# A change to a kernel

A Trainium2 kernel in Tile. Each change is traced through the code before it is run; then its result is given, and at the end why.

## The inputs

From the reference program:

~~~python
D_MODEL = 1024
BATCH = 1
SEQ = 256
DEPTH = 4
CTX_LEN = 256
GRID_W = 64
N_MIXERS = 3
EPS = 1e-6
A_HEADS = 8
A_DK = 64
A_DV = 128
A_QK = A_HEADS * A_DK
A_V = A_HEADS * A_DV
A_IN = 2 * A_QK + 2 * A_V + 4 * A_HEADS
A_CHUNK = 128
A_CONV = 3
A_FORGET_BIAS = 3.0
B_HEADS = 4
B_DK = D_MODEL // 2 // B_HEADS
B_DV = D_MODEL // B_HEADS
B_QK = B_HEADS * B_DK
B_V = B_HEADS * B_DV
B_RANK = 16
B_TAU = 16.0
B_IN = 2 * B_QK + 2 * B_V + 2 * B_RANK
B_CHUNK = 64
C_HEADS = 16
C_DH = D_MODEL // C_HEADS
C_WIN_ROWS = 8
C_WIN_COLS = 16
C_QBLOCK = 16
C_KSPAN = C_QBLOCK + C_WIN_COLS
FFN_DIM = 2816
FFN_CONV = 3
N_A = (DEPTH + 2) // 3
N_B = (DEPTH + 1) // 3
N_C = DEPTH // 3
kernel_name = "hybrid_mlstm_gla_natten_dit"
_drawn_inputs = setup_inputs
def setup_inputs(seed: int = 0) -> dict:
    key = jax.random.key(seed)
    ks = jax.random.split(key, 32)
    D = D_MODEL
    nrm = lambda k, shape, s: jax.random.normal(k, shape, jnp.float32) * s
    forget_off = jnp.tile(jnp.repeat(jnp.array([0.0, A_FORGET_BIAS], jnp.float32), A_HEADS), 2)
    return {
        "x": nrm(ks[0], (BATCH, SEQ, D), 1.0),
        "c": nrm(ks[1], (BATCH, D), 1.0),
        "ctx": nrm(ks[2], (BATCH, CTX_LEN, D), 1.0),
        "c_ctx": nrm(ks[3], (D,), 1.0),
        "w_ada": nrm(ks[4], (DEPTH, D, 6 * D), 0.5 * D ** -0.5),
        "b_ada": nrm(ks[5], (DEPTH, 6 * D), 0.02),
        "norm_mix": 1.0 + nrm(ks[6], (DEPTH, D), 0.02),
        "norm_ffn": 1.0 + nrm(ks[7], (DEPTH, D), 0.02),
        "w_up": nrm(ks[8], (DEPTH, D, 2 * FFN_DIM), D ** -0.5),
        "ffn_conv_w": nrm(ks[9], (DEPTH, FFN_CONV, 2 * FFN_DIM), FFN_CONV ** -0.5),
        "ffn_conv_b": nrm(ks[10], (DEPTH, 2 * FFN_DIM), 0.02),
        "w_down": nrm(ks[11], (DEPTH, FFN_DIM, D), FFN_DIM ** -0.5),
        "a_w_in": nrm(ks[12], (N_A, D, A_IN), D ** -0.5),
        "a_b_gate": nrm(ks[13], (N_A, 4 * A_HEADS), 0.1) + forget_off,
        "a_conv_w": nrm(ks[14], (N_A, A_CONV, 2 * A_QK), A_CONV ** -0.5),
        "a_conv_b": nrm(ks[15], (N_A, 2 * A_QK), 0.02),
        "a_w_out": nrm(ks[16], (N_A, A_V, D), A_V ** -0.5),
        "b_w_in": nrm(ks[17], (N_B, D, B_IN), D ** -0.5),
        "b_w_a2": nrm(ks[18], (N_B, 2, B_RANK, B_QK), B_RANK ** -0.5),
        "b_b_a": nrm(ks[19], (N_B, 2, B_QK), 0.1),
        "b_norm": 1.0 + nrm(ks[20], (N_B, B_DV), 0.02),
        "b_w_out": nrm(ks[21], (N_B, B_V, D), B_V ** -0.5),
        "c_w_in": nrm(ks[22], (N_C, D, 3 * D), D ** -0.5),
        "c_rpb": nrm(ks[23], (N_C, C_HEADS, 2 * C_WIN_ROWS - 1, 2 * C_WIN_COLS - 1), 0.1),
        "c_w_out": nrm(ks[24], (N_C, D, D), D ** -0.5),
        "norm_final": 1.0 + nrm(ks[25], (D,), 0.02),
    }
def setup_inputs(seed=0):
    import zlib
    import numpy as np
    out = dict(_drawn_inputs(seed))
    spreads = {}
    factors = {'norm_mix': 3.85,
     'norm_ffn': 4.448,
     'ffn_conv_b': 4.699,
     'a_conv_b': 10.843,
     'b_b_a': 5.017,
     'b_norm': 8.0,
     'c_rpb': 36.396,
     'norm_final': 8.069}
    for name, (base, spread) in spreads.items():
        noise = np.random.default_rng([zlib.crc32(name.encode()), seed]).standard_normal(out[name].shape)
        drawn = base * np.exp(spread * noise) if base else spread * noise
        out[name] = __import__('jax').numpy.asarray(drawn.astype(out[name].dtype))
    for name, factor in factors.items():
        out[name] = (out[name] * factor).astype(out[name].dtype)
    return out
~~~

## The kernel

This version passes the check below. Parts that the changes do not touch are left out, as marked.

~~~python
import math
from contextlib import ExitStack
import concourse.bass as bass
import concourse.tile as tile
from concourse import mybir
from concourse.masks import make_identity
from concourse._compat import with_exitstack
F32 = mybir.dt.float32
F32R = mybir.dt.float32r
U8 = mybir.dt.uint8
AF = mybir.ActivationFunctionType
ALU = mybir.AluOpType
AX = mybir.AxisListType
PSUM = bass.MemoryType.PSUM
P = 128
D = 1024
KT = D // P
SEG = 256
T = 2 * SEG
DEPTH = 4
EPS = 1e-6
FF = 2816
FT = FF // P
GROUPS = [(0, 7), (7, 14), (14, 22)]
NEG = -1e30
LEVELS = [1, 2, 4, 8, 16, 32, 64]
RATE = 1.3
# ... lines 28 to 39 stand in the diff
         {2: 896, 3: 1024}, {3: 1152}]
OFF_B = [{0: 0, 2: 128, 3: 256}, {j: 384 + 128 * j for j in range(4)},
         {2: 896}, {2: 1024, 3: 1152}]
DW = 1280
class Stream:
    def __init__(self, nc):
        self.nc = nc
        self.rings = {}
        self.slots = []
        self.raws = []
        self.raws_open = False
        self.events = []
        self.later = []
        self.phase = None
    def add(self, fn, *units):
        self.events.append((fn, units, self.phase))
# ... lines 56 to 65 left out
    def plan(self):
        self.units = [u + (ph,) for _, us, ph in self.events for u in us]
        self.ring = ["w" if u[0] in "wnpac" else u[0] for u in self.units]
        self.order = {}
        for u, r in enumerate(self.ring):
            self.order.setdefault(r, []).append(u)
# ... lines 72 to 75 left out
        self.held = {}
# ... lines 77 to 81 left out
    def load(self):
        while True:
            best = None
            for r, us in self.order.items():
# ... lines 86 to 90 left out
                elif r in self.rings and (self.budget > 0 if self.raws_open else us[p] < self.order["w"][0]):
                    ok = p < self.rings[r][0] or self.taken[us[p - self.rings[r][0]]]
# ... lines 93 to 101 left out
            src = self.units[u][1]
# ... lines 103 to 107 left out
            else:
                self.budget -= 1
                self.raw[u] = t = self.rings[r][1]()
            self.nc.sync.dma_start(t[:, 0:src.shape[1]], src)
            self.when[u] = self.event
    def pump(self):
        nc = self.nc
        self.load()
        tiles = self.order["w"]
        while self.nsp < len(tiles):
            u = tiles[self.nsp]
            kind, src, _ = self.units[u]
# ... lines 120 to 125 left out
            m = src.shape[1]
            r, rslot = self.raw[u]
            hi_on, lo_on = self.engines(kind, self.nsp, self.units[u][2])
            if hi_on == "act":
                nc.scalar.activation(hi[:, 0:m], r[:, 0:m], AF.Identity)
            else:
                nc.gpsimd.tensor_scalar(hi[:, 0:m], r[:, 0:m], 1.0, 0.0, ALU.mult, ALU.add)
# ... lines 133 to 135 left out
            self.raws.append(rslot)
            self.nsp += 1
            self.load()
    def free(self, *ws):
        for w in ws:
            u = w[2]
            if u in self.held:
                self.slots.append(self.held.pop(u))
# ... lines 144 to 146 left out
        self.slots = [s for s in self.slots if s[1] != phase]
        self.raws = [s for s in self.raws if s[1] != phase]
    def run(self):
        self.plan()
        done = 0
        for fn, us, _ in self.events:
# ... lines 153 to 158 left out
            later, self.later = self.later, []
            fn(*args)
            for f in later:
                f()
            for u in mine:
                self.taken[u] = True
                self.raw[u] = self.split[u] = None
                if u in self.held:
                    self.slots.append(self.held.pop(u))
            done += len(us)
@with_exitstack
def backbone(ctx, tc, a, probe=None, depth=DEPTH):
    nc = tc.nc
    V, S, G, PE = nc.vector, nc.scalar, nc.gpsimd, nc.tensor
    cp = ctx.enter_context(tc.tile_pool(name="const", bufs=1))
    wraw = ctx.enter_context(tc.tile_pool(name="wraw", bufs=1))
    wsp = ctx.enter_context(tc.tile_pool(name="wsp", bufs=1))
    act = ctx.enter_context(tc.tile_pool(name="act", bufs=1))
    tmp = ctx.enter_context(tc.tile_pool(name="tmp", bufs=1))
    psp = ctx.enter_context(tc.tile_pool(name="psp", bufs=1, space=PSUM))
    def psum(tag, name):
        return psp.tile([P, 512], F32, tag=tag, name=name, bufs={"mm": 2, "s": 3, "av": 3}[tag])
    st = Stream(nc)
    def add_slots(pool, n, phase):
        for k in range(n):
            def make(k=k):
                return [pool.tile([P, 1024], F32R, tag=f"w{part}{k}", name="w" + part) for part in ("hi", "lo")]
            st.slots.append((make, phase))
    add_slots(wsp, 4, None)
    def add_raws(pool, n, phase):
        for k in range(n):
            st.raws.append((lambda k=k: pool.tile([P, 1024], F32, tag=f"raw{k}", name="raw"), phase))
    def open_weights():
        add_raws(wraw, 3, None)
# ... lines 193 to 199 stand in the diff
    V.memset(ones, 1.0)
    onesr = ones[:, 0:1].to_broadcast([P, SEG])
    epsc = cp.tile([P, 1], F32, name="epsc")
    V.memset(epsc, EPS)
    def load(name, shape, dt=F32):
        t = cp.tile([P] + list(shape), dt, name=name)
        return t
    x = act.tile([P, KT, T], F32, name="x")
    st32 = load("st32", [KT, 32])
    V.memset(st32, 0.0)
    nc.sync.dma_start(st32[:, :, 0:2], a["s"])
    for kt in range(0, KT, 2):
        nc.scalar.dma_start(x[:, kt:kt + 2, :], a["x"][:, kt:kt + 2, :])
    S.activation(st32[:, :, 0:2], st32[:, :, 0:2], AF.Silu)
    small = {}
    for nm, shp in (("b_ada", [DEPTH, 48]), ("gn", [2 * DEPTH + 1, KT]), ("selq", [8]),
                    ("acw", [2, 8, 4]), ("abg", [2]),
                    ("bba", [8]), ("bnorm", [2])):
        small[nm] = load("c_" + nm, shp)
    def load_small(names):
        for nm in names:
            nc.scalar.dma_start(small[nm], a[nm])
    msk = cp.tile([P, 7, P], U8, name="gmsk")
    gmf = []
    mods = [None] * DEPTH
    amul = [None] * DEPTH
    def mcol(i, m, v, kt):
# ... lines 227 to 237 stand in the diff
                          start=(kt == 0), stop=(kt == KT - 1), skip_group_check=True)
# ... lines 239 to 269 stand in the diff
        for idx, (kw, tl) in enumerate(kts):
            wh = hi[:, kw * P:kw * P + P]
            wl = lo[:, kw * P:kw * P + P]
            PE.matmul(ps, wh, tl[:, 0, cols], start=(start and idx == 0), stop=False, skip_group_check=True)
            PE.matmul(ps, wl, tl[:, 0, cols], start=False, stop=False, skip_group_check=True)
            PE.matmul(ps, wh, tl[:, 1, cols], start=False, stop=(stop and idx == n - 1),
                      skip_group_check=True)
    def dense2(psa, psb, wa, wb, cols, kts):
        for kt in kts:
            dense(psa, wa, cols, [kt], kt[0] == 0, kt[0] == KT - 1)
            dense(psb, wb, cols, [kt], kt[0] == 0, kt[0] == KT - 1)
    h = [None] * KT
    y = {}
    def htiles():
        return [(k, h[k]) for k in range(KT)]
# ... lines 285 to 289 left out
    def square(ot, seg, first, last, later=None):
        src = x[:, ot, SEGS[seg]]
        if first:
            sqacc[seg] = tmp.tile([P, SEG], F32, tag="sqacc", name="sqacc", bufs=2)
            S.activation(sqacc[seg], src, AF.Square)
            return
        t = tmp.tile([P, SEG], F32, tag="ns", name="sq", bufs=5)
        S.activation(t, src, AF.Square)
        if last:
            sqlast[seg] = t
        elif later is not None:
            later.append(lambda: V.tensor_tensor(sqacc[seg], sqacc[seg], t, ALU.add))
        else:
            (V if ot > 5 else G).tensor_tensor(sqacc[seg], sqacc[seg], t, ALU.add)
# ... lines 304 to 306 left out
    def norm_pe(seg):
        if early[seg]:
            return
        nps[seg] = psum("av", "nps")
        PE.matmul(nps[seg][:, 0:SEG], ones, sqacc[seg], start=True, stop=False)
        PE.matmul(nps[seg][:, 0:SEG], ones, sqlast[seg], start=False, stop=True)
    def rsqrt(r, t, b, ps, scale):
        S.activation(t, ps, AF.Ln, bias=epsc, scale=scale)
        V.tensor_scalar(b, ps, scale, EPS, ALU.mult, ALU.add)
        S.activation(r, t, AF.Exp, scale=-0.5)
        V.tensor_tensor(t, r, r, ALU.mult)
        V.scalar_tensor_tensor(t, t, -0.5, b, ALU.mult, ALU.mult)
        V.scalar_tensor_tensor(r, t, 1.5, r, ALU.add, ALU.mult)
    def ln_tables():
        S.preload_act_table_set("natural_log_exp_and_others")
    def norm_rs(seg):
# ... lines 323 to 325 left out
        t = tmp.tile([P, SEG], F32, tag="ns", name="rln", bufs=5)
        b = tmp.tile([P, SEG], F32, tag="ns", name="rms", bufs=5)
        rstd[seg] = tmp.tile([P, SEG], F32, tag="rstd", name="rstd", bufs=2)
        rsqrt(rstd[seg], t, b, nps[seg][:, 0:SEG], 1.0 / D)
    def norm_ew(i, w, seg, fresh, mid=None):
        norm_rs(seg)
        sh = 0 if w == 0 else 3
        us = [None] * KT
        for kt in range(KT + 1):
            if kt < KT:
                if fresh:
                    h[kt] = act.tile([P, 2, T], F32R, tag="h", name="h", bufs=KT)
                u = us[kt] = tmp.tile([P, SEG], F32, tag="ns", name="nu", bufs=5)
                V.scalar_tensor_tensor(u, x[:, kt, SEGS[seg]], amul[i][:, w, seg, kt:kt + 1], rstd[seg],
                                       ALU.mult, ALU.mult)
                S.activation(h[kt][:, 0, SEGS[seg]], u, AF.Identity, bias=mcol(i, sh, seg, kt))
            if kt > 0:
                k = kt - 1
                V.scalar_tensor_tensor(h[k][:, 1, SEGS[seg]], us[k], mcol(i, sh, seg, k),
                                       h[k][:, 0, SEGS[seg]].bitcast(F32), ALU.add, ALU.subtract)
            if mid and kt in mid:
                mid[kt]()
    def xupd(i, m, ot, seg, ps, first=False, last=False, sq=True, later=None):
        V.scalar_tensor_tensor(x[:, ot, SEGS[seg]], ps, mcol(i, m, seg, ot), x[:, ot, SEGS[seg]],
                               ALU.mult, ALU.add)
        if sq:
            square(ot, seg, first, last, later)
    def out_units(i, m, src, tiles_of, sq, segs, boundary, more=None, rate=1):
        cols = ALL if len(segs) == 2 else SEGS[1]
        n = T if len(segs) == 2 else SEG
        def upd(ot, ps, c0):
            for sgi, sg in enumerate(segs):
                xupd(i, m, ot, sg, ps[:, c0 + sgi * SEG:c0 + sgi * SEG + SEG],
                     first=(ot == 0), last=(ot == KT - 1), sq=sq)
        def pair0(w0, w1):
            p0, p1 = psum("mm", "o0"), psum("mm", "o1")
# ... lines 362 to 368 left out
        def quad0(*ws):
            ps = []
            for o2 in (0, 2):
                for ot, k in ((0, 0), (0, 2), (1, 0), (1, 2), (0, 4), (1, 4)):
                    ot += o2
                    if k == 0:
                        ps.append(psum("s" if o2 else "mm", "o"))
# ... lines 376 to 385 left out
        st.add(quad0 if more else pair0, *[(wk, src[ot]) for ot in range(first)])
        def one(ot):
            def body(w):
                p = psum("mm", "o")
                dense(p[:, 0:n], w, cols, tiles_of(), True, True)
                upd(ot, p, 0)
            return body
        end = KT - 2 if boundary else KT
        for ot in range(first, end):
            st.add(one(ot), (wk, src[ot]))
        if boundary:
            bk = "c" if len(segs) == 2 else wk
            st.add(boundary, (bk, src[6]), (bk, src[7]))
    def boundary(i, m, tiles_of, ni, nw, segs):
        def body(w6, w7):
            kts = tiles_of()
            if len(segs) == 2:
                c = psum("mm", "bc")
                dense(c[:, 0:SEG], w6, SEGS[0], kts, True, True)
                dense(c[:, SEG:T], w7, SEGS[0], kts, True, True)
                xupd(i, m, 6, 0, c[:, 0:SEG])
                xupd(i, m, 7, 0, c[:, SEG:T], last=True)
                ln_tables()
                l = psum("mm", "bl")
                dense(l[:, 0:SEG], w6, SEGS[1], kts, True, True)
                norm_pe(0)
                dense(l[:, SEG:T], w7, SEGS[1], kts, True, True)
                adds = []
                def latents():
                    xupd(i, m, 6, 1, l[:, 0:SEG], later=adds)
                    xupd(i, m, 7, 1, l[:, SEG:T], last=True)
                norm_ew(ni, nw, 0, True, {3: latents, 5: lambda: adds[0]()})
                st.free(w6, w7)
            else:
                for ot, w in ((6, w6), (7, w7)):
                    p = psum("mm", "bo")
                    dense(p[:, 0:SEG], w, SEGS[1], kts, True, True)
                    xupd(i, m, ot, 1, p[:, 0:SEG], last=(ot == 7))
                ln_tables()
                norm_pe(1)
                if ni is not None:
                    norm_ew(ni, nw, 1, True)
        return body
    def first_tiles(i, w, tiles, segs):
# ... lines 430 to 432 left out
        def body(*ws):
            kts = htiles()
            def one(t, seg, tag, mid=None):
                p = psum(tag, "fr")[:, 0:SEG]
                dense(p, ws[t], SEGS[seg], kts[0:4], True, False)
                if mid:
                    mid()
                dense(p, ws[t], SEGS[seg], kts[4:], False, True)
                return p
            if len(segs) == 2:
                ca, cb = psum("mm", "fa")[:, 0:SEG], psum("s", "fb")[:, 0:SEG]
                out = [(0, ca), (1, cb)]
                dense2(ca, cb, ws[0], ws[1], SEGS[0], kts)
                for t, tag in ((2, "mm"), (3, "s")):
                    if 0 in need[t]:
                        out.append((t, one(t, 0, tag, (lambda: norm_pe(1)) if t == 2 else None)))
                norm_ew(i, w, 1, False)
                for t, p in out:
                    evs[t](p, 0)
            la, lb = psum("s", "fa")[:, 0:SEG], psum("av", "fb")[:, 0:SEG]
            dense2(la, lb, ws[0], ws[1], SEGS[1], kts)
            st.free(ws[0], ws[1])
            evs[0](la, 1)
            evs[1](lb, 1)
            for t in range(2, n):
                p = one(t, 1, ("s", "av")[t - 2])
                st.free(ws[t])
                evs[t](p, 1)
        st.add(body, *[("p" if t > 1 and len(segs) == 2 else "w", tiles[t][0]) for t in range(n)])
    def split_out(dst, src_f32, cols):
        S.activation(dst[:, 0, cols], src_f32, AF.Identity)
        V.tensor_tensor(dst[:, 1, cols], src_f32, dst[:, 0, cols].bitcast(F32), ALU.subtract)
    def conv3(dst, ps, cw, seg):
        S.activation(dst, ps, AF.Identity, bias=cw[:, 3:4], scale=cw[:, 1:2])
        V.scalar_tensor_tensor(dst[:, :, 1:SEG], ps[:, :, 0:SEG - 1], cw[:, 0:1], dst[:, :, 1:SEG],
                               ALU.mult, ALU.add)
        V.scalar_tensor_tensor(dst[:, :, 0:SEG - 1], ps[:, :, 1:SEG], cw[:, 2:3], dst[:, :, 0:SEG - 1],
                               ALU.mult, ALU.add)
    def seg3(ap):
        return ap.rearrange("p (s t) -> p s t", t=SEG)
    def ffn(i, segs, nxt):
# ... lines 474 to 487 left out
        def flush(n=2):
            while pend and n:
                pend.pop(0)()
                n -= 1
        def evac(k, which, ps, cs):
            w = ps.shape[1]
            if which == 0:
                ub["a"] = tmp.tile([P, T], F32, tag="ua", name="ua", bufs=2)[:, 0:w]
# ... lines 496 to 498 left out
            ua, ug = ub["a"], tmp.tile([P, T], F32, tag="ug", name="ug", bufs=2)[:, 0:w]
# ... lines 500 to 504 left out
            def product():
                V.tensor_tensor(ua, ua, ug, ALU.mult)
                S.activation(y[k][:, 0, cs], ua, AF.Identity)
            def low():
                V.tensor_tensor(y[k][:, 1, cs], ua, y[k][:, 0, cs].bitcast(F32), ALU.subtract)
            pend.extend([product, low])
            if k >= npair:
                flush()
        def ev(k, which):
            return lambda ps, seg: evac(k, which, ps, SEGS[seg])
        st.phase = "ffn%d" % i
        es = ExitStack()
        def open_pool():
            pool = es.enter_context(tc.tile_pool(name=f"ff{i}", bufs=1))
# ... lines 519 to 524 stand in the diff
                nc.sync.dma_start(mf, a["gmask"])
                gmf.append(mf)
        def close_pool():
            st.drop("ffn%d" % i)
            es.close()
        st.add(open_pool)
        first_tiles(i, 1, [(a["w_up"][i, t], ev(t // 2, t % 2), segs) for t in range(2 * npair)], segs)
        def pair(k):
            def bodya(wa):
                pa = psum("mm", "pa")
                dense(pa[:, 0:n], wa, cols, htiles(), True, True)
                evac(k, 0, pa[:, 0:n], cols)
            def bodyg(wg):
                pg = psum("s", "pg")
# ... lines 539 to 544 left out
        k = npair
        for g, (g0, g1) in enumerate(GROUPS):
            upto = min(g1 + 1, FT)
            while k < upto:
                pair(k)
                if i == 0 and k == 6:
                    st.add(mask_to_bytes)
                k += 1
            def tiles(g0=g0, g1=g1):
                flush()
                return [(t - g0, y[t]) for t in range(g0, g1)]
            lastg = g == len(GROUPS) - 1
            out_units(i, 5, [a["w_down"][g][i, ot] for ot in range(KT)], tiles, lastg, segs,
# ... lines 558 to 569 stand in the diff
        st.phase = None
    def mask_to_bytes():
        V.tensor_copy(msk.rearrange("p l j -> p (l j)"), gmf[0])
    def v_events(src, ngroups, put, more=None, per=0):
        for g in range(ngroups):
            stt = {}
            for kp in range(4):
                def body(w, g=g, kp=kp, stt=stt):
                    hi, lo = w[0:2]
                    if kp == 0:
                        stt["ps"] = [psum("av", "v0"), psum("av", "v1"), psum("mm", "v2"), psum("mm", "v3")]
                    for c in range(4):
                        ps = stt["ps"][c]
                        cs = slice(128 * c, 128 * c + 128)
                        for k2 in range(2):
                            kt = 2 * kp + k2
                            wh, wl = hi[:, 512 * k2:512 * k2 + 512], lo[:, 512 * k2:512 * k2 + 512]
                            PE.matmul(ps, h[kt][:, 0, cs], wh, start=(kt == 0), stop=False)
                            PE.matmul(ps, h[kt][:, 0, cs], wl, start=False, stop=False)
                            PE.matmul(ps, h[kt][:, 1, cs], wh, start=False, stop=(kt == KT - 1))
                        if kp == 3:
                            put(g, c, ps)
                        if more and c % 2:
                            more(per)
                st.add(body, ("w", src[g, kp]))
    def halves(u, evac, tag="mm", cols=ALL, n=T):
        s = {}
        def b0(w):
            s["w"] = w
            s["p"] = psum(tag, "hf")
# ... lines 600 to 604 left out
    def stepper(steps):
        it = iter(steps)
        acc = [0.0]
        def more(k):
            acc[0] += k
            while acc[0] > 0:
# ... lines 611 to 616 left out
                acc[0] -= f
        return more
    def interleave(dense_units, more, per):
        for b0, b1, u in dense_units:
            def body(w, b0=b0, b1=b1):
                b0(w)
                more(per)
                b1(w)
                more(per)
            st.add(body, ("w", u))
    def mlstm(i, j, last):
# ... lines 628 to 634 left out
        acw = small["acw"]
        def start():
# ... lines 637 to 639 left out
            G.memset(mp["v"][:, :, :, 128:130], 2.0)
# ... lines 641 to 650 left out
        def ev_gate(ps, seg):
            bg = small["abg"][:, j:j + 1]
            S.activation(mp["F"][:, SEGS[seg]], ps[0:64], AF.Identity, bias=bg[0:64])
            S.activation(mp["I"][:, SEGS[seg]], ps[64:128], AF.Identity, bias=bg[64:128])
        def qk_evac(dst, tix):
            def f(ps, cs):
                z = tmp.tile([P, T], F32, tag="ua", name="z", bufs=2)
                t = tmp.tile([P, T], F32, tag="ug", name="zt", bufs=2)
# ... lines 659 to 661 left out
                V.scalar_tensor_tensor(dst[:, cs], t[:, 0:w], 1.0, z[:, 0:w], ALU.add, ALU.mult)
# ... lines 663 to 667 left out
        def gates():
            p = mp["p"]
            F, I = mp["F"], mp["I"]
            t0 = tmp.tile([P, T], F32, tag="ua", name="gt0", bufs=2)
            t1 = tmp.tile([P, T], F32, tag="ug", name="gt1", bufs=2)
            S.preload_act_table_set("natural_log_exp_and_others")
            S.activation(t0[0:64], F, AF.Abs)
            S.activation(t0[0:64], t0[0:64], AF.Exp, scale=-1.0)
# ... lines 676 to 678 left out
            for sg in range(2):
                a0 = sg * SEG
                V.tensor_tensor_scan(g[0:32, a0:a0 + SEG], onesr[0:32], F[0:32, a0:a0 + SEG], 0.0,
                                     ALU.mult, ALU.add)
                rv = slice(a0 + SEG - 1, a0 - 1 if a0 else None, -1)
                V.tensor_tensor_scan(g[32:64, rv], onesr[32:64], F[32:64, rv], 0.0, ALU.mult, ALU.add)
# ... lines 685 to 704 left out
        def gates2():
            p = mp["p"]
            I, m = mp.pop("gate")
            pt = psum("s", "gT")
            for c in range(4):
                PE.transpose(pt[:, 128 * c:128 * c + 64], I[:, 128 * c:128 * c + 128], ident[0:64, 0:64])
                PE.transpose(pt[:, 128 * c + 64:128 * c + 128], m[:, 128 * c:128 * c + 128], ident[0:64, 0:64])
            aT = p.tile([P, 4, 64], F32, name="aT")
            em = p.tile([P, 4, 64], F32, name="em")
            pv = pt.rearrange("p (c r) -> p c r", r=128)
            V.tensor_copy(aT, pv[:, :, 0:64])
            S.activation(em, pv[:, :, 64:128], AF.Exp, scale=-1.0)
            V.tensor_scalar(em, em, 2.0, None, ALU.mult)
# ... lines 718 to 725 left out
        def ev_o0(ps, seg):
            if seg == 0:
                mp["o"][0] = mp["p"].tile([P, T], F32, tag="osg", name="osg", bufs=3)
            S.activation(mp["o"][0][:, SEGS[seg]], ps, AF.Tanh, scale=0.5)
# ... lines 730 to 736 left out
        def put_v(g, c, ps):
            dst = mp["v"][:, c, 4 * g:4 * g + 4, 0:128]
            src = ps.rearrange("p (h d) -> p h d", d=128)
            (S.copy if c % 2 else V.tensor_copy)(dst, src)
# ... lines 741 to 749 left out
        def o_unit(hd):
            def evac(ps):
                t = mp["p"].tile([P, T], F32, tag="osg", name="osg", bufs=3)
                mp["o"][hd] = t
                S.activation(t[:, 0:n], ps, AF.Tanh, scale=0.5)
# ... lines 755 to 758 left out
        def decay(hd, d):
# ... lines 760 to 762 left out
            ps = psum("av", "nmb")
            PE.matmul(ps, mp["sel"][:, c:c + 1].to_broadcast([P, P]), mp["nm"], start=True, stop=True)
# ... lines 765 to 772 left out
            for s in range(4):
                js = [jj for (s2, jj) in blocks if s2 == s and jj != s]
                runs = []
                for jj in js:
                    if runs and runs[-1][-1] == jj - 1:
                        runs[-1].append(jj)
                    else:
                        runs.append([jj])
# ... lines 781 to 787 left out
        def apply(hd, d):
            nm, off, blocks = dirs[d]
            Dt = hs[hd]["D" + nm]
            for s in range(4):
                js = [jj for (s2, jj) in blocks if s2 == s]
                runs = []
                for jj in js:
                    if runs and runs[-1][-1] == jj - 1:
                        runs[-1].append(jj)
                    else:
                        runs.append([jj])
                bank, base = hs[hd]["S"][s]
                for r in runs:
                    o, w = off[s][r[0]], 128 * len(r)
                    c0 = base + 128 * r[0]
                    V.scalar_tensor_tensor(Dt[:, o:o + w], bank[:, c0:c0 + w], 0.125, Dt[:, o:o + w],
                                           ALU.mult, ALU.mult)
        def scores(hd):
            r0 = 64 * (hd % 2)
            q, k = mp["q"][hd // 2], mp["k"][hd // 2]
            if last:
                b0, b1 = psum("s", "sc"), psum("s", "sc")
                banks = [(b0, -256), (b0, 0), (b1, -256), (b1, 0)]
            else:
                b0, b1, b2 = psum("s", "sc"), psum("s", "sc"), psum("s", "sc")
                banks = [(b0, 0), (b1, 0), (b2, -256), (b2, 0)]
            hs[hd]["S"] = banks
            for s in range(4):
                bank, base = banks[s]
                j0 = 256 if (last or s >= 2) else 0
                PE.matmul(bank[:, base + j0:base + 512], k[r0:r0 + 64, 128 * s:128 * s + 128],
                          q[r0:r0 + 64, j0:512], start=True, stop=True)
        def av(hd, d):
# ... lines 821 to 823 left out
            for half in ([1] if last else [0, 1]):
                ps = psum("av", "avp")
                for jj in (2 * half, 2 * half + 1):
                    ss = [s for (s, j2) in blocks if j2 == jj]
                    dst = ps[:, 130 * (jj % 2):130 * (jj % 2) + 130]
                    for s in ss:
                        o = off[s][jj]
                        PE.matmul(dst, Dt[:, o:o + 128], mp["v"][:, s, hd, :], start=(s == ss[0]),
                                  stop=(s == ss[-1]))
                pv = ps[:, 0:260].rearrange("p (c e) -> p c e", e=130)
                den = pv[:, :, 128:129]
                em = mp["em"][:, 2 * half:2 * half + 2, c:c + 1]
                r = tmp.tile([P, 2, 1], F32, tag="rden", name="rden", bufs=4)
                V.tensor_tensor(r, den, em, ALU.max)
                V.scalar_tensor_tensor(r, den, -1.0, r, ALU.mult, ALU.max)
                V.reciprocal(r, r)
                if d == 0:
                    t = mp["p"].tile([P, 2, 128], F32, tag="hh", name="hh", bufs=4)
                    V.tensor_tensor(t, pv[:, :, 0:128], r.to_broadcast([P, 2, 128]), ALU.mult)
                    hs[hd]["h", half] = t
                else:
                    t = hs[hd]["h", half]
                    for c2 in range(2):
                        V.scalar_tensor_tensor(t[:, c2, :], pv[:, c2, 0:128], r[:, c2, :], t[:, c2, :],
                                               ALU.mult, ALU.add)
        def gate(hd):
            ps = psum("av", "hT")
            for c in jl:
                c0 = 128 * c - (256 if last else 0)
# ... lines 853 to 894 left out
        src = [a["a_out"][j, ot] for ot in range(KT)]
        out_units(i, 2, src, yt, True, segs, boundary(i, 2, yt, i, 1, segs), more)
        st.add(close)
    def gla(i):
# ... lines 899 to 941 left out
                e = tmp.tile([P, T], F32, tag="ua", name="re", bufs=2)
# ... lines 943 to 1036 left out
        def level(hd, li):
            pv = level_mm(hd, li)
            if li >= 0:
                prepare(hd, li + 3)
            level_put(hd, li, pv)
        def offdiag(hd):
            E = hs[hd].pop(("E", 7))
            ps = psum("s", "od")
            for n_, (s, jj) in enumerate(((0, 1), (1, 0), (2, 3), (3, 2))):
                PE.matmul(ps[:, 128 * n_:128 * n_ + 128], E[:, 1, 128 * s:128 * s + 128],
# ... lines 1047 to 1050 left out
        def cross(hd):
            E = hs[hd].pop(("E", 8))
            ps = psum("s", "cx")
            for s in range(2):
                for d in range(2):
                    c0 = SEG * d + 128 * s
                    PE.matmul(ps[:, SEG * s:SEG * s + SEG], E[:, 1, c0:c0 + 128], E[:, 0, SEGS[d]],
# ... lines 1058 to 1061 left out
        def av(hd):
            at = hs[hd]["AT"]
            for e in range(2):
                ps = psum("av", "go")
                for s in range(4):
                    c0 = hd * 256 + 128 * e
                    if s < 2:
                        PE.matmul(ps, mp["v"][:, s, c0:c0 + 128], at_cols(at, s, 0, T), start=(s == 0), stop=False,
                                  skip_group_check=True)
                    else:
                        PE.matmul(ps[:, SEG:T], mp["v"][:, s, c0:c0 + 128], at_cols(at, s, SEG, SEG), start=False,
                                  stop=(s == 3), skip_group_check=True)
# ... lines 1074 to 1078 left out
        def ssum(hd):
            sq = hs[hd].pop("sq")
            hs[hd]["n"] = pn = psum("av", "on")
            for e in range(2):
                PE.matmul(pn, ones, sq[:, e, :], start=(e == 0), stop=(e == 1))
        def fin(hd, part):
            if part == 0:
                t = hs[hd]["rs"] = mp["p"].tile([P, T], F32, tag="ors", name="ors", bufs=1)
                ln_tables()
                rsqrt(t, tmp.tile([P, T], F32, tag="ua", name="rt", bufs=2),
                      tmp.tile([P, T], F32, tag="ug", name="rb", bufs=2), hs[hd]["n"], 1.0 / 256)
                return
            e = part - 1
            o = tmp.tile([P, T], F32, tag="ua", name="on", bufs=2)
            V.scalar_tensor_tensor(o, hs[hd]["o", e], small["bnorm"][:, e:e + 1], hs[hd]["rs"],
                                   ALU.mult, ALU.mult)
            g = mp["r"].pop(2 * hd + e)
            V.tensor_tensor(g, g, o, ALU.mult)
            split_out(new_y(2 * hd + e), g, ALL)
            if e == 1:
                del hs[hd]
        def put_v(g, c, ps):
            (S.copy if c % 2 else V.tensor_copy)(mp["v"][:, c, 512 * g:512 * g + 512], ps)
        def head(hd):
            level(hd, -1)
            yield CW[0]
            for li in range(7):
                level(hd, li)
                if hd > 0 and li in FL:
                    fin(hd - 1, FL.index(li))
# ... lines 1109 to 1117 left out
            av(hd)
# ... lines 1119 to 1121 left out
        def program():
            decays = [f for hd in (1, 2, 3) for f in (lambda hd=hd: decays1(hd), lambda hd=hd: decays2(hd))]
            for n in range(3):
                prepare(0, n)
                decays.pop(0)()
                yield CW[6]
            for hd in range(4):
                for w in head(hd):
                    if decays:
                        decays.pop(0)()
                        w += CW[1]
                    yield w
            for part in range(3):
                fin(3, part)
# ... lines 1136 to 1141 left out
        yt = lambda: [(k, y[k]) for k in range(KT)]
        src = [a["b_out"][ot] for ot in range(KT)]
        out_units(i, 2, src, yt, True, [0, 1], boundary(i, 2, yt, i, 1, [0, 1]), more)
        st.add(lambda: es.close())
    def na(i):
# ... lines 1147 to 1149 left out
        def start():
            p = mp["p"] = es.enter_context(tc.tile_pool(name=f"na{i}", bufs=1))
# ... lines 1152 to 1157 left out
        def ev_q(dst, ps, cs0, n):
            for sg in range(n // SEG):
                c0 = cs0 + SEG * sg
                src = ps[:, SEG * sg:SEG * sg + SEG]
                if c0 == 0:
                    S.activation(dst[:, 0:SEG], src, AF.Identity, scale=0.125)
                else:
                    S.activation(dst[:, SEG:T].rearrange("p (t n) -> p t n", n=128)[:, :, ::-1],
                                 src.rearrange("p (t n) -> p t n", n=128), AF.Identity, scale=0.125)
# ... lines 1167 to 1188 left out
        def bias_load(hd):
# ... lines 1190 to 1194 left out
            G.tensor_tensor(b, b, mp["cm"][:, None, :].to_broadcast([P, 6, 64]), ALU.add)
            mp["B"][hd] = b
        def scores(hd):
            r0 = 64 * (hd % 2)
            q, k = mp["q"][hd // 2], mp["k"][hd // 2]
            B = mp["B"].pop(hd)
            hs[hd] = {}
            pc = psum("s", "sx")
            for t in range(2):
                PE.matmul(pc[:, SEG * t:SEG * t + SEG], q[r0:r0 + 64, 128 * t:128 * t + 128], k[r0:r0 + 64, 0:SEG],
                          start=True, stop=True)
            p = mp["p"]
            sums = tmp.tile([P, 4], F32, tag="nsum", name="nsum", bufs=2)
            mx = tmp.tile([P, 4], F32, tag="nmx", name="nmx", bufs=2)
# ... lines 1209 to 1215 left out
            for t in range(2):
                ps = psum("s", "sl")
                PE.matmul(ps, q[r0:r0 + 64, SEG + 128 * t:SEG + 128 * t + 128], k[r0:r0 + 64, :],
# ... lines 1219 to 1225 left out
                el.append(e)
            hs[hd].update(ec=ec, el=el, sums=sums)
        def norm(hd):
            z = hs[hd]
            V.reciprocal(z["sums"], z["sums"])
            for t in range(2):
                V.tensor_scalar(z["ec"][:, t, :], z["ec"][:, t, :], z["sums"][:, 2 + t:3 + t], None, ALU.mult)
                V.tensor_scalar(z["el"][t], z["el"][t], z["sums"][:, t:t + 1], None, ALU.mult)
        def trans(hd):
            z = hs[hd]
            pt = mp["p"].tile([P, 6, SEG], F32, tag="PT", name="PT", bufs=2)
            ps = psum("av", "tx")
            for c in range(2):
                for t in range(2):
                    PE.transpose(ps[:, SEG * c + 128 * t:SEG * c + 128 * t + 128],
                                 z["ec"][:, t, 128 * c:128 * c + 128], ident)
            S.copy(pt[:, 0:2, :].rearrange("p c q -> p (c q)"), ps)
            for hf in range(2):
                ps = psum("av", "tl")
                for c in range(2):
                    for t in range(2):
                        k0 = 128 * (2 * hf + c)
                        PE.transpose(ps[:, SEG * c + 128 * t:SEG * c + 128 * t + 128],
                                     z["el"][t][:, k0:k0 + 128], mp["ai"])
                (S.copy if hf else V.tensor_copy)(pt[:, 2 + 2 * hf:4 + 2 * hf, :].rearrange("p c q -> p (c q)"), ps)
            hs[hd] = pt
        def av(pr):
            ps = psum("av", "no")
            for c in range(6):
                for e in range(2):
# ... lines 1256 to 1259 left out
                    PE.matmul(ps[64 * e:64 * e + 64, cs], mp["v"][:, ch, 64 * hd:64 * hd + 64], hs[hd][:, c, :],
                              start=(c in (0, 2)), stop=(c in (1, 5)), skip_group_check=True)
            del hs[2 * pr], hs[2 * pr + 1]
            split_out(new_y(pr), ps, ALL)
        steps = []
        for pr in range(9):
            def n1(pr=pr):
# ... lines 1267 to 1270 left out
            def n2(pr=pr):
# ... lines 1272 to 1274 left out
                if pr > 0:
                    av(pr - 1)
# ... lines 1277 to 1285 left out
            steps += [n1, n2, n3, n4]
# ... lines 1287 to 1293 left out
        yt = lambda: [(k, y[k]) for k in range(KT)]
        src = [a["c_out"][ot] for ot in range(KT)]
        out_units(i, 2, src, yt, True, [0, 1], boundary(i, 2, yt, i, 1, [0, 1]), more)
        st.add(lambda: es.close())
    with tc.manual_schedule():
        def prologue():
            load_small(["selq", "b_ada", "gn", "acw", "abg", "bba", "bnorm"])
            for kt in range(KT):
                for sg in range(2):
                    square(kt, sg, kt == 0, kt == KT - 1)
        def first_stats():
            for sg in range(2):
                norm_pe(sg)
            for sg in range(2):
                norm_rs(sg)
                early[sg] = True
        st.add(prologue)
        st.add(ln_tables)
# ... lines 1312 to 1318 stand in the diff
            V.tensor_scalar(small["bnorm"], small["bnorm"], 0.5, None, ALU.mult)
            V.tensor_scalar(small["acw"], small["acw"], 0.5, None, ALU.mult)
        st.add(first_norm)
        for i in range(depth):
            last = i == DEPTH - 1
            segs = [1] if last else [0, 1]
            e0 = len(st.events)
            if i % 3 == 0:
                mlstm(i, i // 3, last)
            elif i % 3 == 1:
                gla(i)
            else:
                na(i)
# ... lines 1332 to 1338 stand in the diff
                    for _ in range(SCHED[min(n_, len(SCHED) - 1)]):
                        if rest:
                            st.add(*rest.pop())
                assert not rest
            if probe:
                st.add(lambda i=i: nc.sync.dma_start(probe["m%d" % i], x))
            ffn(i, segs, (i + 1, 0) if i + 1 < depth else (None, None))
            if probe:
                st.add(lambda i=i: nc.sync.dma_start(probe["f%d" % i], x))
        def final():
            if depth < DEPTH:
                return
            norm_rs(1)
            for kt in range(KT):
                o = tmp.tile([P, SEG], F32, tag="ns", name="fo", bufs=5)
                V.scalar_tensor_tensor(o, x[:, kt, SEGS[1]], small["gn"][:, 2 * DEPTH, kt:kt + 1], rstd[1],
                                       ALU.mult, ALU.mult)
                nc.sync.dma_start(a["out"][:, kt, :], o)
        st.add(final)
        st.run()
def layout(**inp):
# ... lines 1360 to 1371 left out
    o["x"] = xc.T.reshape(KT, P, T).transpose(1, 0, 2)
    o["s"] = np.stack([f["c_ctx"], f["c"][0]], -1).reshape(KT, P, 2).transpose(1, 0, 2)
    o["w_ada"] = f["w_ada"].reshape(DEPTH, KT, P, 3, 2, 1024).transpose(0, 3, 1, 4, 2, 5)
    o["b_ada"] = cols(f["b_ada"])
    gn = []
    for i in range(DEPTH):
        gn += [f["norm_mix"][i], f["norm_ffn"][i]]
    o["gn"] = cols(np.stack(gn + [f["norm_final"]]))
# ... lines 1380 to 1386 left out
    ain, av, abg = [], [], []
    for j in range(2):
# ... lines 1389 to 1392 left out
        for r0, c0 in ((0, 8), (32, 24), (64, 0), (96, 16)):
            gp[:, r0:r0 + 8] = gt[:, c0:c0 + 8]
            bp[r0:r0 + 8] = f["a_b_gate"][j][c0:c0 + 8]
        ain.append(np.concatenate([tiles(gp), tiles(w[:, 0:1024]), tiles(w[:, 2048:3072])]))
        av.append(vtiles(w[:, 1024:2048]))
        abg.append(bp)
    o["a_in"] = np.stack(ain)
    o["a_v"] = np.stack(av)
# ... lines 1401 to 1428 left out
    o["selq"] = sel
# ... lines 1430 to 1447 left out
def kernel(**inputs):
# ... lines 1449 to 1457 left out
    args["out"] = nc.dram_tensor("out_0_dram", (P, KT, SEG), F32, kind="ExternalOutput").ap()
# ... lines 1459 to 1463 left out
~~~

## The check

Each version is built for the chip and then run in the instruction-level simulator with its race detector on. The run must end, and the outputs must be finite and agree with the reference within bounds. A version can fail by a data race, a semaphore race, a deadlock, NaN or inf, wrong values, a read of memory that it has not written, or a refusal by the build. The simulator fills memory that was never written with NaN and refuses most reads of bytes that still belong to an earlier tile. Tile gives a tile its slot at its first write; tiles of one tag take their slots in the order in which the code first writes them, while other ready work may be reordered; a deadlock over slots is found when the kernel is built. The race detector takes semaphore waits and drains, with what follows from them, as order. Queue order serves between TensorE's matmuls and transposes, except in the row-tile case below; on another engine it does not order a compute instruction's write after an earlier compute instruction's read, whatever the distance. It also counts as data races, when nothing orders them, two engines on one PSUM bank and 32-partition quadrant, reads included; two matmuls from different row tiles of one tiling mode into one bank and quadrant; and two Pool instructions in which different Q7 cores both read or both write the same 16 partitions, the cores being counted from each operand's start partition. A wait on an engine's compute instruction covers its earlier compute instructions. Most reads of SBUF or PSUM bytes last written under another tensor's name are refused, padding included.

## Change 1, to the kernel above

~~~diff
--- before.py
+++ after.py
@@ -28,12 +28,14 @@
 FL = (0, 1, 2)
 VR = 0.4
 CW = (0.4, 0.4, 0.7, 0.7, 0.4, 0.3, 1)
-SCHED = [0, 2, 1, 1, 1, 1, 1, 1, 1, 1, 1]
+SCHED = [0, 2, 2, 2, 2, 2, 2, 2, 2, 2, 2, 2]
+ADA_ON = "act"
+YRING = 4
 EXTRA = [4,4,4,4]
 ADA_FROM = 3
 WENG = [[("pool", "dve"), ("act", "pool"), ("act", "pool")], [("act", "dve"), ("act", "pool"), ("act", "pool")]]
 XRAW = [2,2,2,4]
-NADA = 4
+NADA = 3
 ALL = slice(0, T)
 SEGS = (slice(0, SEG), slice(SEG, T))
 OFF_F = [{j: 128 * j for j in range(4)}, {j: 512 + 128 * (j - 1) for j in range(1, 4)},
@@ -193,7 +195,7 @@
         st.raws_open = True
         st.budget = 0
         st.load()
-    st.rings["y"] = (6, lambda: act.tile([P, 1024], F32, tag="y", name="yraw", bufs=8))
+    st.rings["y"] = (YRING, lambda: act.tile([P, 1024], F32, tag="y", name="yraw", bufs=8))
     ident = cp.tile([P, P], F32, name="ident")
     make_identity(nc, ident)
     ones = cp.tile([P, P], F32, name="ones")
@@ -227,11 +229,11 @@
         c = m * KT + kt
         return mods[i][:, c // 16, v, c % 16:c % 16 + 1]
     ada_ps = {}
-    def ada_step(i, q, kt):
+    def ada_step(q, kt):
         def body(r0, r1):
             if kt == 0:
-                ada_ps[i, q] = psum("s" if (i, q) == (0, 1) else "av", "ada")
-            ps = ada_ps[i, q]
+                ada_ps[q] = psum("av", "ada")
+            ps = ada_ps[q]
             for j in range(4):
                 r = (r0, r1)[j // 2]
                 PE.matmul(ps[32 * j:32 * j + 32, :], st32[:, kt, :], r[:, (j % 2) * 512:(j % 2) * 512 + 512],
@@ -239,31 +241,74 @@
             if kt == KT - 1:
                 sb = tmp.tile([P, 512], F32, tag="ua", name="adasb", bufs=2)
                 S.activation(sb, ps, AF.Identity)
-                st.later.append(lambda: ada_fin(i, q, sb))
-        r = "y" if i == 0 else "f%d" % i
-        return body, (r, a["w_ada"][i, q, kt, 0]), (r, a["w_ada"][i, q, kt, 1])
-    def ada_fin(i, q, sb):
+                del ada_ps[q]
+                def fin():
+                    pt = psum("av", "adat")
+                    for cc in range(4):
+                        PE.matmul(pt[:, 8 * cc:8 * cc + 8], sb[:, 128 * cc:128 * cc + 128], small["selq"],
+                                  start=True, stop=True)
+                    new_mods(0)
+                    pv = pt[:, 0:32].rearrange("p (c j v) -> p j c v", j=4, v=2)
+                    for hf in range(2):
+                        ada_put(0, q, hf, [pv[:, 2 * hf:2 * hf + 2, :, v] for v in range(2)])
+                st.later.append(fin)
+        return body, ("y", a["w_ada"][0, q, kt, 0]), ("y", a["w_ada"][0, q, kt, 1])
+    def new_mods(i):
         if mods[i] is None:
             mods[i] = cp.tile([P, 3, 2, 16], F32, tag="mod", name="mod", bufs=2)
             amul[i] = cp.tile([P, 2, 2, KT], F32, tag="amul", name="amul", bufs=2)
-        del ada_ps[i, q]
-        pt = psum("mm" if (i, q) == (0, 2) else "s", "adat")
-        for cc in range(4):
-            PE.matmul(pt[:, 8 * cc:8 * cc + 8], sb[:, 128 * cc:128 * cc + 128], small["selq"],
-                      start=True, stop=True)
+    def ada_put(i, q, hf, src):
         for v in range(2):
             V.tensor_tensor(
-                mods[i][:, q, v, :].rearrange("p (j c) -> p j c", c=4),
-                pt[:, 0:32].rearrange("p (c j v) -> p j c v", j=4, v=2)[:, :, :, v],
-                small["b_ada"][:, i, 16 * q:16 * q + 16].rearrange("p (j c) -> p j c", c=4),
+                mods[i][:, q, v, 8 * hf:8 * hf + 8].rearrange("p (j c) -> p j c", c=4), src[v],
+                small["b_ada"][:, i, 16 * q + 8 * hf:16 * q + 8 * hf + 8].rearrange("p (j c) -> p j c", c=4),
                 ALU.add)
-        if q in (0, 2):
-            w = 0 if q == 0 else 1
-            m = 1 if q == 0 else 4
-            c0 = (m * KT) % 16
+        if (q, hf) in ((0, 1), (2, 0)):
             for v in range(2):
-                V.scalar_tensor_tensor(amul[i][:, w, v, :], mods[i][:, q, v, c0:c0 + KT], 1.0,
-                                       small["gn"][:, 2 * i + w, :], ALU.add, ALU.mult)
+                V.scalar_tensor_tensor(amul[i][:, q // 2, v, :], mods[i][:, q, v, 8 * hf:8 * hf + 8], 1.0,
+                                       small["gn"][:, 2 * i + q // 2, :], ALU.add, ALU.mult)
+    ada_acc = {}
+    ada_end = []
+    def ada_unit(i, q, hf, kt, alloc):
+        def body(r):
+            s0, s1 = st32[:, kt, 0:1], st32[:, kt, 1:2]
+            if kt == 0:
+                while ada_end:
+                    ada_end.pop()()
+                ada_acc[0], ada_acc[1] = alloc(), alloc()
+                S.activation(ada_acc[0], r, AF.Identity, scale=s0)
+                S.activation(ada_acc[1], r, AF.Identity, scale=s1)
+                return
+            V.scalar_tensor_tensor(ada_acc[0], r, s0, ada_acc[0], ALU.mult, ALU.add)
+            if ADA_ON == "act":
+                S.activation(r, r, AF.Identity, scale=s1)
+                G.tensor_tensor(ada_acc[1], ada_acc[1], r, ALU.add)
+            elif ADA_ON == "pool":
+                G.tensor_scalar(r, r, s1, None, ALU.mult)
+                G.tensor_tensor(ada_acc[1], ada_acc[1], r, ALU.add)
+            else:
+                V.scalar_tensor_tensor(ada_acc[1], r, s1, ada_acc[1], ALU.mult, ALU.add)
+            if kt == KT - 1:
+                accs = ada_acc.pop(0), ada_acc.pop(1)
+                ada_end.append(lambda: ada_sum(i, q, hf, accs))
+                st.later.append(lambda: [ada_end.pop()() for _ in ada_end[:]])
+        return body, ("y" if i == 0 else "f%d" % i, a["w_ada"][i, q, kt, hf])
+    def ada_sum(i, q, hf, accs):
+        ps = psum("av", "ada")
+        for j in range(4):
+            PE.matmul(ps[32 * j:32 * j + 32, :], ones[:, 0:32], accs[j // 2][:, (j % 2) * 512:(j % 2) * 512 + 512],
+                      start=True, stop=True, skip_group_check=True)
+        sb = tmp.tile([P, 512], F32, tag="ua", name="adasb", bufs=2)
+        S.activation(sb, ps, AF.Identity)
+        def fin():
+            pt = psum("av", "adat")
+            for cc in range(4):
+                PE.matmul(pt[:, 8 * cc:8 * cc + 8], sb[:, 128 * cc:128 * cc + 128], small["selq"],
+                          start=True, stop=True)
+            new_mods(i)
+            pv = pt[:, 0:32].rearrange("p (c j v) -> p j c v", j=4, v=2)
+            ada_put(i, q, hf, [pv[:, 2 * v:2 * v + 2, :, 0] for v in range(2)])
+        st.later.append(fin)
     def dense(ps, w, cols, kts, start, stop):
         hi, lo = w[0:2]
         n = len(kts)
@@ -519,6 +564,7 @@
             add_slots(pool, EXTRA[i], "ffn%d" % i)
             add_raws(pool, XRAW[i], "ffn%d" % i)
             if i + 1 < depth:
+                st.acc = lambda: pool.tile([P, 1024], F32, tag="acc", name="acc", bufs=2)
                 st.rings["f%d" % (i + 1)] = (NADA, lambda: pool.tile([P, 1024], F32, tag="ada", name="ada", bufs=NADA))
             if i == 0:
                 mf = act.tile([P, 2, T], F32, tag="y", name="gmf", bufs=8).rearrange("p a b -> p (a b)")[:, 0:7 * P]
@@ -558,12 +604,14 @@
                       boundary(i, 5, tiles, nxt[0], nxt[1], segs) if lastg else None)
         new = st.events[e0:]
         del st.events[e0:]
-        ada = [ada_step(i + 1, q, kt) for q in range(3) for kt in range(KT)] if i + 1 < depth else []
+        ada = [ada_unit(i + 1, q, hf, kt, lambda: st.acc()) for q in range(3) for hf in range(2)
+               for kt in range(KT)] if i + 1 < depth else []
+        na = len(ada)
         ada.reverse()
         n0, n1 = ADA_FROM, len(new) - 3
         for m, e in enumerate(new):
             st.events.append(e)
-            while ada and (m - n0) * 24 >= (24 - len(ada)) * (n1 - n0):
+            while ada and (m - n0) * na >= (na - len(ada)) * (n1 - n0):
                 st.add(*ada.pop())
         assert not ada
         st.add(close_pool)
@@ -1312,7 +1360,7 @@
         for kt in range(KT):
             if kt == KT - 1:
                 st.add(first_stats)
-            st.add(*ada_step(0, 0, kt))
+            st.add(*ada_step(0, kt))
         st.add(open_weights)
         def first_norm():
             norm_ew(0, 0, 0, True)
@@ -1332,7 +1380,8 @@
             if i == 0:
                 ev = st.events[e0:]
                 del st.events[e0:]
-                rest = [ada_step(0, q, kt) for q in (1, 2) for kt in range(KT)]
+                rest = [ada_unit(0, q, hf, kt, lambda: act.tile([P, 1024], F32, tag="y", name="acc", bufs=8))
+                        for q in (1, 2) for hf in range(2) for kt in range(KT)]
                 rest.reverse()
                 for n_, e in enumerate(ev):
                     st.events.append(e)
~~~

### Trace

1. Hunks in order.
 - Constants: SCHED gives 2 units per event from index 1; new `ADA_ON = "act"`, `YRING = 4`; NADA 4 to 3.
 - Ring "y": depth 6 to 4, tag still 8 slots.
 - `ada_step`: layer 0, q 0 only, PSUM "av" for both `ada` and `adat`. `new_mods`, `ada_put` split out.
 - New `ada_unit` and `ada_sum`: products accumulated in SBUF, then the four ones-matmuls and the selq transposition.
 - `ffn` pool: new tag "acc", 2 x 4096 B; "ada" has 3 slots; 48 single units instead of 24 double ones.
 - Main: `ada_step(0, kt)`; 32 units in mixer 0, with accumulators in tag "y".

2. Are names and arities right? `ada_unit` returns a body and one unit, and `body(r)` takes one argument; `ada_step` keeps two. `st.acc` is set in `open_pool`, an event that runs before any unit of that layer, and `lambda: st.acc()` looks it up late. `na = len(ada)` is local to `ffn`, which does not call `na(i)`. The argument-building lines of `run` are left out; the unit form (kind, source) is unchanged.

3. Is the maths the same? `layout` makes w_ada [DEPTH, 3, KT, 2, P, 1024], so `[i, q, kt, hf]` is [128, 1024] for modulation m = 2q + hf. `ada_acc[v][p, n]` sums r times s_v over kt: trip 0 writes with ACT; trips 1 to 7 add. `ones[:, 0:32]` then sums the partitions, so every row of quadrant j equals the total: j = 0, 1 are v = 0 halves, j = 2, 3 are v = 1.
 After selq, `pv` is [P, j, c, v], and `pv[:, 2*v:2*v+2, :, 0]` takes row 32j of j = 2v, 2v+1, shape [P, 2, 4]. The old reading took column v at rows 32j+v, so column 0 is row 32j. The destination `8*hf:8*hf+8` as (j c) gives column 4j+c, which `mcol` reads at c%16 with c = 8m+kt. For m = 3: c//16 = 1, offset 8, hf 1. Correct.

4. The amul condition: scales are m = 1 (q 0, hf 1) and m = 4 (q 2, hf 0). `(q, hf) in ((0, 1), (2, 0))` names exactly those, with w = q // 2 being 0 or 1. In `ada_step`, `r = (r0, r1)[j // 2]` makes hf = j // 2, matching `pv[:, 2*hf:2*hf+2, :, v]`. Both agree.

5. `later` timing. `run` takes the old list before `fn`, so an appended function runs after the next event's body. Unit kt = 7 appends the drain of `ada_end`. If the next event is a kt = 0 unit, its `while ada_end` calls `ada_sum` first, and the later drain iterates an empty list. Otherwise the drain calls `ada_sum`. Either way `fin` runs one event later. Each `accs` tuple is popped before replacement, so no group is lost.

6. Does the last group of a layer arrive in time? At m = n1 = len(new)-3 the condition holds for any len, so all 48 are out and the assertion passes. Event len-2 is followed by `ada_sum`; the boundary, len-1, by `fin` for q 2, hf 1. The boundary's norm needs only q 0 of the next layer, finished long before. `close_pool` comes after the accumulators' last read. In mixer 0, 32 units end at event 16, well ahead of the output units that read m = 2.

7. Slots of tag "y" in mixer 0. Ring depth 4 means a fifth raw load waits for `taken`. Counting the ring and the accumulators alone, at a kt = 0 unit 4 raws are outstanding, the old pair has its matmuls already issued, and the new pair makes 6 unfinished tiles of 8; the old pair still draining makes 8. The old design had 6 raws, so room left for mixer outputs in program order is the same two. Finishing at event 16 instead of 15 is one event later; which event first writes a `new_y` tile is in lines left out. A conflict looks unlikely. Every wait is on earlier code.
 "acc" with 2 slots: trip 0's ACT write waits on the `ada_sum` matmuls issued just before it. No cycle.

8. PSUM tag "av", 3 banks. In `v_events` two are held over four events; `ada_sum` takes the third, ACT evacuates it, and `adat` can reuse it in `fin`. The old q 2 also held one "av" bank for eight units, so peak occupancy does not grow. Startup: `ada`, two `nps`, then `adat` after `S.activation(sb, ps, ...)` and both `norm_rs` are issued. It fits.

9. The four matmuls of `ada_sum` write quadrants 0 to 3 of one bank, each with start. The Trainium skill's PSUM page says a first matmul clears bits per bank and written quadrant, and that different column tiles may share a bank. K is 128, so there is a single row tile. No collision.

10. In-place `S.activation(r, r, AF.Identity, scale=s1)`: V reads r just before, G reads r after, then DMA reuses the slot. These are tile accesses, so V-to-ACT, ACT-to-Pool and Pool-to-DMA waits come from tracking. `scale` as a [128, 1] operand is legal, as in `conv3`. Pool adds on full 128 partitions in SBUF, so cores match. `ada_acc` is completely written at trip 0; s0, s1 come from the Silu'd columns 0 and 1.

11. Tag "ua", 2 slots: `sb` lives about one event, as before. A pair's `ua` is flushed at its gate half when k >= npair, so the peak is one `ua` plus one `sb`. The early `flush` for k < npair is partly left out.

12. Space, per partition, layers 0 to 2, in bytes.
 - const about 5440 for the printed tags (ident 512, ones 512, st32 1024, b_ada 768, gn 288, acw 256, msk 896, mod 768, amul 256, the rest 32 each).
 - act 16384 + 32768 + 32768 = 81920.
 - wsp 32768, wraw 12288.
 - tmp 2048 + 5120 + 2048 + 4096 + 4096 + 256 = 17664.
 - ffn 32768 + 8192 + 12288 + 8192 = 61440.
 Sum 211520, against about 208 KiB. It leaves about 1,300 B; tags in left-out lines could eat into that, but none printed does.

13. Forecast. No printed line yields a certain fault. The riskiest new access is the accumulators sharing tag "y" with the ring, closed by `YRING = 4` with `taken`, and by `ada_sum` being issued before `alloc()`. Remaining risks are the narrow space in step 12 and slot pressure with unseen mixer lines. A pass is expected.

Verdict before the run: it passes the check (chance of passing: 77 in 100).

### Result

The version passed the check.

## Why change 1 passed

A near version deadlocked:

~~~text
DeadlockException: Deadlock detected!
Tile raw_1896 (needed by I-1897, InstDMACopy from kernel.py::113) is waiting for a slot of tag 'raw0' of pool 'wraw' (bufs=1); all of that tag's slots are held by raw_1584.
Tile adat_1885 (needed by I-1886, InstMatmult from kernel.py::306) is waiting for a slot of tag 's' of pool 'psp' (bufs=3); all of that tag's slots are held by sc_1806, sc_1807, sc_1808.
If the tiles on a line above must be live at the same time, raise bufs= for their tag or give some of them another tag.
  line 1508, in kernel: with tile.TileContext(nc) as tc:
~~~

From that version to this one:

~~~diff
--- before.py
+++ after.py
@@ -244,5 +244,5 @@
                 del ada_ps[q]
                 def fin():
-                    pt = psum("s", "adat")
+                    pt = psum("av", "adat")
                     for cc in range(4):
                         PE.matmul(pt[:, 8 * cc:8 * cc + 8], sb[:, 128 * cc:128 * cc + 128], small["selq"],
@@ -302,5 +302,5 @@
         S.activation(sb, ps, AF.Identity)
         def fin():
-            pt = psum("s", "adat")
+            pt = psum("av", "adat")
             for cc in range(4):
                 PE.matmul(pt[:, 8 * cc:8 * cc + 8], sb[:, 128 * cc:128 * cc + 128], small["selq"],
~~~

The fragile place is the PSUM tag of `adat`. In mixer 0 a unit's `fin` runs from `st.later`, between mixer events, while `stepper` has some head's steps half done.

`scores(hd)` in the non-last layer takes `b0, b1, b2 = psum("s", "sc"), psum("s", "sc"), psum("s", "sc")`, all three banks of "s", and leaves them in `hs[hd]["S"]`. Their readers are in `apply`, a separate function.

With `pt = psum("s", "adat")` placed between them, `adat_1885` waits for `sc_1806, sc_1807, sc_1808`. The readers that would free those banks likely come later in the code, behind `adat`'s own transposition matmuls. The build finds the cycle. The wait on `raw0` is likely a consequence.

This version says `pt = psum("av", "adat")`. In the printed `av`, each `avp` bank is written and read within the same call, so no such hold spans calls there. `v_events` keeps two "av" banks over four events, leaving the third. `ada` and `adat` can share it, because `S.activation(sb, ps, AF.Identity)` reads `ada` before `fin` is called.

The rule, from the message and the kernel's `tc.manual_schedule()`, is that in a fixed engine order a tile needing a slot cannot wait on tiles whose last readers come behind its own instructions. Readers of `nmb` and `hT` are left out; the pass covers them.

On a chip. No chip run of this version is shown, and a pass in the simulator leaves that open.

The trace in hindsight. Step 8 decided it, partly: it counts "av" against `v_events` and startup, but never asks why "s" would fail, with three `sc` banks held between `scores` and `apply`. Step 13 ranked the y ring as riskiest; the near version's run showed the weak place was the `adat` tag.

Step 6 is off by one event, harmlessly: at least 20 pairs of two events and 20 output events make `new` at least 60 long, so `n1 - n0` is at least 54, the 48th unit already comes after event len-4, `ada_sum` follows event len-3 and `fin` follows len-2, before the boundary. Recounted, 32 units at two per event from event 1 end at event 16, and step 12 sums to 211520 bytes, about 1,300 under the limit. Steps 2, 7, 11 and 12 rested partly on left-out lines, step 7 also on a guess. The pass settles for the simulator check the doubts on space and on slots of "y", "ua" and "av".

To carry over. When a change inserts deferred PSUM work between the steps of an interleaved mixer under `tc.manual_schedule()`, list for the chosen tag every bank still held across a step boundary there; a tag that one step takes completely and a later step reads cannot serve between those two steps when those reads stand behind the deferred work's own instructions in an engine's fixed order.
